# A change to a kernel

A Trainium2 kernel in raw Bass. Each change is traced through the code before it is run; then its result is given, and at the end why.

## The inputs

From the reference program:

~~~python
D_MODEL = 1024
BATCH = 1
SEQ = 128
DEPTH = 1
DEC_BATCH = 1
DEC_SEQ = 512
PAST_LEN = 128
GRID_W = 64
N_FOURIER_GROUPS = 4
FOURIER_GROUP_DIM = 128
D_FOURIER = N_FOURIER_GROUPS * FOURIER_GROUP_DIM
RWKV_HEAD_DIM = 64
D_RWKV = D_MODEL
N_RWKV_HEADS = D_RWKV // RWKV_HEAD_DIM
LORA_W = 64
LORA_A = 64
LORA_G = 128
N_DIR = 2
SHORT_CONV = 3
GN_EPS = 64e-5
N_EXPERTS = 16
CAPACITY_FACTOR = 2
D_EXPERT = 2048
LN_EPS = 1e-5
DEEPNORM_ALPHA = (2.0 * DEPTH) ** 0.25
DEEPNORM_BETA = (8.0 * DEPTH) ** -0.25
IN_WIDTHS = (D_FOURIER, 3 * D_RWKV, N_DIR * LORA_W, N_DIR * LORA_A, LORA_G, D_MODEL, D_MODEL)
D_IN = sum(IN_WIDTHS)
SPLIT_POINTS = tuple(sum(IN_WIDTHS[:i + 1]) for i in range(len(IN_WIDTHS) - 1))
kernel_name = "fnet_rwkv7_ec_moe_diffusion_step"
_drawn_inputs = setup_inputs
def setup_inputs(seed: int = 0) -> dict:
    key = jax.random.key(seed)
    ks = iter(jax.random.split(key, 40))
    nrm = lambda shape, s: jax.random.normal(next(ks), shape, jnp.float32) * s
    D, R, H, N, E, L = D_MODEL, D_RWKV, N_RWKV_HEADS, RWKV_HEAD_DIM, N_EXPERTS, DEPTH
    conv_center = jnp.zeros((SHORT_CONV, 1), jnp.float32).at[SHORT_CONV // 2].set(1.0)
    return {
        "x_prompt": nrm((BATCH, SEQ, D), 1.0),
        "x_sample": nrm((DEC_BATCH, DEC_SEQ, D), 1.0),
        "state_fwd": nrm((DEC_BATCH, L, H, N, N), 0.5),
        "state_bwd": nrm((DEC_BATCH, L, H, N, N), 0.5),
        "c": nrm((DEC_BATCH, D), 1.0),
        "c_ctx": nrm((D,), 1.0),
        "w_ada": nrm((L, D, 6 * D), 0.5 * D ** -0.5),
        "b_ada": nrm((L, 6 * D), 0.02),
        "w_in": nrm((L, D, D_IN), D ** -0.5),
        "conv_w": conv_center + nrm((L, SHORT_CONV, 3 * R), 0.2),
        "w_decay0": jax.random.uniform(next(ks), (L, N_DIR, R), jnp.float32, -6.0, -1.0),
        "w_decay_up": nrm((L, N_DIR, LORA_W, R), 0.1 * LORA_W ** -0.5),
        "a0": nrm((L, N_DIR, R), 0.1),
        "a_up": nrm((L, N_DIR, LORA_A, R), 0.1 * LORA_A ** -0.5),
        "g_up": nrm((L, LORA_G, R), LORA_G ** -0.5),
        "k_k": 0.85 + nrm((L, R), 0.05),
        "k_a": 1.0 + nrm((L, R), 0.05),
        "r_k": nrm((L, H, N), 0.1),
        "gn_g": 1.0 + nrm((L, R), 0.05),
        "gn_b": nrm((L, R), 0.02),
        "w_fo": nrm((L, D_FOURIER, D), D_FOURIER ** -0.5),
        "w_ro": nrm((L, R, D), R ** -0.5),
        "w_out": nrm((L, D, D), DEEPNORM_BETA * D ** -0.5),
        "ln1_g": 1.0 + nrm((L, D), 0.05),
        "ln1_b": nrm((L, D), 0.02),
        "w_router": nrm((L, D, E), D ** -0.5),
        "w_e1": nrm((L, E, D, D_EXPERT), D ** -0.5),
        "w_e3": nrm((L, E, D, D_EXPERT), D ** -0.5),
        "w_e2": nrm((L, E, D_EXPERT, D), DEEPNORM_BETA * D_EXPERT ** -0.5),
        "ln2_g": 1.0 + nrm((L, D), 0.05),
        "ln2_b": nrm((L, D), 0.02),
    }
def setup_inputs(seed=0):
    import zlib
    import numpy as np
    out = dict(_drawn_inputs(seed))
    spreads = {}
    factors = {'state_fwd': 8.0,
     'state_bwd': 8.0,
     'w_decay_up': 7.616,
     'gn_g': 27.6,
     'gn_b': 64.0,
     'ln1_b': 2.833,
     'ln2_b': 2.772}
    for name, (base, spread) in spreads.items():
        noise = np.random.default_rng([zlib.crc32(name.encode()), seed]).standard_normal(out[name].shape)
        drawn = base * np.exp(spread * noise) if base else spread * noise
        out[name] = __import__('jax').numpy.asarray(drawn.astype(out[name].dtype))
    for name, factor in factors.items():
        out[name] = (out[name] * factor).astype(out[name].dtype)
    return out
~~~

## The kernel

This version passes the check below. Parts that the changes do not touch are left out, as marked.

~~~python
from contextlib import ExitStack
import numpy as np
import concourse.bass as bass
from concourse import mybir
F32, F32R, BF16 = mybir.dt.float32, mybir.dt.float32r, mybir.dt.bfloat16
ALU = mybir.AluOpType
ACT = mybir.ActivationFunctionType
P = 128
DM = 1024
KD = DM // P
LAT, CTX = 512, 128
TOK = LAT + CTX
NT = TOK // P
CT = NT - 1
HD = 64
# ... lines 16 to 18 left out
NE = 16
DE = 2048
CAP_L, CAP_C = 2 * LAT // NE, 2 * CTX // NE
CAP = CAP_L + CAP_C
FQ = 4
FW = DE // FQ
LEVELS = 7
DECAY = float(np.exp(-0.5))
ALPHA = float(2.0 ** 0.25)
# ... lines 28 to 57 left out
    c["iota_slot"] = np.tile(np.arange(1, CAP + 1, dtype=np.float32), (P, 1))
# ... lines 59 to 61 left out
def front_phase(nc, d, ident, x, hT, lora):
    CW, CP, NR = 256, 4, 6
    RW = CP * CW
    NL = 3 * P
    with ExitStack() as ctx:
        sb = lambda n, s: ctx.enter_context(nc.sbuf_tensor(n, s, F32))
        sem = lambda n: ctx.enter_context(nc.semaphore(n))
# ... lines 69 to 71 left out
        bias, mod = sb("b_ada_sb", [P, NR, CW]), sb("mod_sb", [P, NR, CW])
# ... lines 73 to 78 left out
        wide = [ctx.enter_context(nc.psum_tensor(f"ps_in{j}", [P, 1024], F32)) for j in range(4)]
# ... lines 80 to 83 left out
        s_mtr, s_mt, s_out = sem("s_modT_tr"), sem("s_modT"), sem("s_mod_out")
        s_w, s_dft = sem("s_w_first"), sem("s_dft")
        s_tr, s_ht = sem("s_x_tr"), [sem("s_hT_dve"), sem("s_hT_act")]
# ... lines 87 to 168 left out
            def turn_x(k):
                if k >= 3:
                    pe.wait_ge(s_ht[(k - 3) % 2], (k - 3) // 2 + 1)
                for t in range(NT):
                    if k == 0:
                        pe.wait_ge(s_x[t], 16)
                    last = pe.transpose(wide[k % 3][:, t * P:(t + 1) * P], x[:, t, k * P:(k + 1) * P], ident[:, :])
                last.then_inc(s_tr, 1)
# ... lines 177 to 257 left out
def scan_phase(nc, d, ident, hT, lora, spare):
    NG, NPROB = NT, 4
    ORDER = [0, 3, 1, 2, 4]
    POS = {g: n for n, g in enumerate(ORDER)}
    GROUPS, CHUNKS, BANKS = ((0, 2), (2, 4), (4, 5)), (slice(0, 4, 3), slice(1, 3, 1), slice(4, 5, 1)), ((0, 1), (2, 3), (4, 5))
# ... lines 263 to 267 left out
    HALVES = (slice(0, HD), slice(HD, P))
# ... lines 269 to 275 left out
    with ExitStack() as ctx:
        sb = lambda n, s, dt=F32: ctx.enter_context(nc.sbuf_tensor(n, s, dt))
        sem = lambda n: ctx.enter_context(nc.semaphore(n))
# ... lines 279 to 287 left out
        sg = [sb(f"sg{n}", [P, TOK]) for n in range(2)]
        rate = [sb(f"rate{n}", [P, TOK]) for n in range(2)]
        G, e1, e2 = sb("G_T", [P, TOK]), sb("e1_T", [P, TOK]), sb("e2_T", [P, TOK])
        AR = [[sb(f"AR{m}{n}", [P, NT, 2, P]) for n in range(2)] for m in range(2)]
        K = [sb(f"K{n}", [P, TOK]) for n in range(2)]
        B = [sb(f"B{n}", [P, TOK]) for n in range(2)]
# ... lines 294 to 298 left out
        TT, M = [spare[:, n * NG * NPROB * P:(n + 1) * NG * NPROB * P].rearrange("p (g q n) -> p g q n", g=NG, q=NPROB)
# ... lines 300 to 320 left out
        s_turn, s_kk, s_pe_turn = sem("s_turn"), sem("s_kk"), sem("s_pe_turn")
# ... lines 322 to 334 left out
        s_mu, s_yc, s_ysq, s_g, s_gs, s_var, s_vare, s_std, s_yg, s_ygo = (
            sem("s_mean_mm"), sem("s_y_centred"), sem("s_y_sq"), sem("s_g_mm"), sem("s_g_sb"), sem("s_var_mm"),
            sem("s_var_eps"), sem("s_std"), sem("s_yg"), sem("s_yg_out"))
        block = ctx.enter_context(nc.Block())
        rows = [("conv_w", 0, 0, 72), ("w_decay0", 1, 0, 16), ("a0", 1, 16, 16), ("k_k", 1, 32, 8), ("k_a", 1, 40, 8),
                ("r_k", 1, 48, 8), ("gn_g", 1, 56, 8), ("gn_b", 1, 64, 8)]
# ... lines 341 to 581 left out
        def _(pe):
# ... lines 583 to 710 left out
            def part(i, m, n, kind):
                at, k = i * 2 * NT + 2 * CHAIN.index(n), CHAIN.index(n) - 1
                for dr in range(2):
# ... lines 714 to 716 left out
                    if kind == "X":
                        if c != CT:
                            pe.wait_ge(s_sp, i * 2 * CT + 2 * n + dr + 1)
                        for h in range(2):
                            cs = slice(h * HD, (h + 1) * HD)
                            last = pe.matmul(X[:, cs], NRR[:, p0 + h, 0, :], Vt[m][:, c, cs], start=(c == CT or h == 0), stop=(c == CT),
                                             skip_group_check=True)
# ... lines 724 to 726 left out
                    if kind == "U":
                        pe.wait_ge(s_xs, at + dr + 1)
                        for h in range(2):
                            cs = slice(h * HD, (h + 1) * HD)
# ... lines 731 to 736 left out
            def output(m, c):
                Y = F[0][:, c * P:(c + 1) * P]
                for dr in range(2):
                    for h in range(2):
                        p, cs = NPROB * POS[c] + 2 * dr + h, slice(h * HD, (h + 1) * HD)
                        pe.matmul(Y[cs, :], U(dr, c)[:, cs], NRR[:, p, 2, :], start=(dr == 0), stop=False, skip_group_check=True)
                        last = pe.matmul(Y[cs, :], Vt[m][:, c, cs], NRR[:, p, 1, :], start=False, stop=(c == CT and dr == 1),
                                         skip_group_check=True)
                if c != CT:
                    for dr in range(2):
                        last = pe.matmul(Y, Sp(dr, c), AR[m][dr][:, c, 1, :], start=False, stop=(dr == 1), skip_group_check=True)
                return last
            def body(i, m, first, last):
# ... lines 750 to 789 left out
                for dr in range(2):
                    last_ = pe.transpose(bank(5)[:, dr * P:(dr + 1) * P], Sctx[dr][:, :], ident[:, :])
# ... lines 792 to 799 left out
        def _(v):
# ... lines 801 to 839 left out
            def operands(i, m, dr, which):
                for n in which:
                    e = (e1, e2)[(3 * dr + n) % 2]
                    v.wait_ge(s_e, 6 * i + 3 * dr + n + 1)
                    if n == 0:
                        ins = v.tensor_tensor(AR[m][dr][:, :, 1, :], chunks(r), chunks(e), ALU.mult)
                    elif n == 1:
                        ins = v.scalar_tensor_tensor(AR[m][dr][:, :, 0, :], chunks(kk), -1.0, chunks(e), ALU.mult, ALU.mult)
                    else:
                        v.tensor_tensor(K[dr][:, :], K[dr][:, :], e[:, :], ALU.mult)
                        ins = v.tensor_tensor(B[dr][:, :], rate[dr][:, :], e[:, :], ALU.mult)
# ... lines 851 to 853 left out
            def front(n, i, m):
                if n in (J_R, J_K, J_V):
# ... lines 856 to 865 left out
                    for c0, c1 in wide:
                        ins = v.scalar_tensor_tensor(dst[:, c0:c1 - 1], ps[:, c0 + 1:c1], cur[m][:, C_CONV2 + n:C_CONV2 + n + 1],
# ... lines 868 to 914 left out
            def masks(i, n):
                g = ORDER[n]
                for dr in range(2):
                    for h in range(2):
                        p = NPROB * n + 2 * dr + h
                        src = b_pair(p)
# ... lines 921 to 926 left out
            def state(i, m, n):
                for dr in range(2):
# ... lines 929 to 931 left out
                    for h in range(2):
                        hs = slice(h * HD, (h + 1) * HD)
                        src, e = b_chain(dr, c)[hs, 2 * P + h * HD:2 * P + (h + 1) * HD], eT[m][hs, dr, 0, c:c + 1]
                        if c == CT:
                            ins = v.tensor_scalar(Sctx[dr][hs, hs], src, e, None, ALU.mult)
# ... lines 937 to 943 left out
            def body(i, m, first, last):
# ... lines 945 to 950 left out
                for rd in range(TOP):
                    for b in range(NGR):
# ... lines 953 to 955 left out
                        if rd < TOP - 1:
                            v.wait_ge(s_dtt, i * NS + n + 1)
                            if rd < TOP - 2:
                                v.tensor_tensor(wide_of(TD, b), wide_of(TD, b), ps_of(b_z(b), b), ALU.add).then_inc(s_tt, 1)
                            else:
                                for hs in HALVES:
                                    ins = v.tensor_tensor(TT[hs, CHUNKS[b], :, hs], wide_of(TD, b)[hs], ps_of(b_z(b), b)[hs], ALU.add)
                                ins.then_inc(s_tt, 1)
                            v.wait_ge(s_dt, i * ND + n + 1)
                            v.tensor_tensor(wide_of(T, b), wide_of(T, b), ps_of(b_dt(b), b), ALU.add).then_inc(s_t, 1)
# ... lines 966 to 972 left out
def merge_phase(nc, d, ident, hT, x1, h2, affT, posT):
    G1, SH2, SC2 = 2 * DM, 3 * DM, 4 * DM
    with ExitStack() as ctx:
        sb = lambda n, s: ctx.enter_context(nc.sbuf_tensor(n, s, F32))
        sem = lambda n: ctx.enter_context(nc.semaphore(n))
# ... lines 978 to 994 left out
        s_w, s_wo, s_vec, s_x = [sem("s_w_merge0"), sem("s_w_merge1")], sem("s_w_out"), sem("s_vec"), sem("s_x_again")
# ... lines 996 to 1006 left out
        def _(sp):
            def load(i, j):
                for n, (src, col) in enumerate(w_src):
                    sp.dma_start(w[j][n][:, :, :], src[:, :, bass.ds(col + (2 * i + j) * P, P)]).then_inc(s_w[j], 16)
# ... lines 1011 to 1016 left out
            for t in range(NT):
                src = d["x_sample"][0, t * P:(t + 1) * P, :] if t < CT else d["x_prompt"][0]
                sp.dma_start(x1[:, t, :], src).then_inc(s_x, 16)
            for j in range(2):
                for dst, col in ((g1b, G1), (sc2, SC2), (sh2, SH2)):
                    sp.dma_start(dst[j][:, :], d["mod"][j:j + 1, col:col + DM].to_broadcast([P, DM])).then_inc(s_vec, 16)
            sp.dma_start(lng[:, :], d["ln1_g"].to_broadcast([P, DM])).then_inc(s_vec, 16)
            sp.dma_start(lnb[:, :], d["ln1_b"].to_broadcast([P, DM])).then_inc(s_vec, 16)
# ... lines 1025 to 1028 left out
            for t in range(NT):
                sp.wait_ge(s_h2, t + 1)
                sp.dma_start(d["x1"][t * P:(t + 1) * P, :], x1[:, t, :]).then_inc(s_x1, 16)
                sp.dma_start(d["h2"][t * P:(t + 1) * P, :], h2[:, t, :]).then_inc(s_x1, 16)
            sp.wait_ge(s_x1, 2 * 16 * NT)
        @block.scalar
        def _(act):
            with act.Fori(0, KD // 2) as i:
                for j in range(2):
                    act.wait_ge(s_mt, 2 * i + j + 1)
                    for n in range(2):
                        act.wait_ge(s_mm, 8 * i + 4 * j + n + 1)
                        act.activation(gate[n][:, :], F[n][:, 0:TOK], ACT.Sigmoid).then_inc(s_gate, 1)
# ... lines 1042 to 1044 left out
            for t in range(NT):
# ... lines 1046 to 1048 left out
                act.activation(h2T[t % 2][:, :, :], F[t % 2][:, :].rearrange("p (k n) -> p k n", k=KD), ACT.Copy).then_inc(s_h2s, 1)
# ... lines 1050 to 1054 left out
        def _(pe):
            with pe.Fori(0, KD // 2) as i:
                for j in range(2):
                    pe.wait_ge(s_w[j], 64 * i + 64)
# ... lines 1059 to 1097 left out
        def _(v):
            v.sem_inc(s_mt, 1)
            with v.Fori(0, KD // 2) as i:
                for j in range(2):
# ... lines 1102 to 1106 left out
                    v.tensor_tensor(mT[:, bass.ds(2 * i + j, 1), :].rearrange("p a n -> p (a n)"), gate[0][:, :], gate[1][:, :],
                                    ALU.add).then_inc(s_mt, 1)
            v.wait_ge(s_vec, 16 * 8)
            v.wait_ge(s_x, 16 * NT)
            for j in range(2):
                v.tensor_scalar(sc2[j][:, :], sc2[j][:, :], 1.0, None, ALU.add)
            for t in range(NT):
                j = t // CT
                y = h2[:, t, :]
# ... lines 1116 to 1118 left out
                v.scalar_tensor_tensor(x1[:, t, :], x1[:, t, :], ALPHA, y, ALU.mult, ALU.add)
# ... lines 1120 to 1125 left out
                v.tensor_scalar(mv[:, 2:3], mv[:, 1:2], LN_EPS, None, ALU.add).then_inc(s_st, 1)
# ... lines 1127 to 1129 left out
                v.tensor_scalar(x1[:, t, :], x1[:, t, :], mv[:, 0:1], mv[:, 3:4], ALU.subtract, ALU.mult)
# ... lines 1131 to 1133 left out
                v.tensor_tensor(x1[:, t, :], x1[:, t, :], lnb[:, :], ALU.add)
# ... lines 1135 to 1137 left out
                v.tensor_tensor(y, y, sh2[j][:, :], ALU.add).then_inc(s_h2, 1)
            for t in range(NT):
                if t == 0:
                    v.wait_ge(s_lg, NT)
                v.tensor_reduce(sm[:, 2:3], F[2][:, t * NE:(t + 1) * NE], mybir.AxisListType.X, ALU.max)
                v.drain()
                v.tensor_scalar(sm[:, 0:1], sm[:, 2:3], -1.0, None, ALU.mult).then_inc(s_mx, 1)
                v.wait_ge(s_ex, t + 1)
                v.reciprocal(sm[:, 3:4], sm[:, 1:2])
                v.drain()
                v.tensor_scalar(affT[:, t, 0:NE], affT[:, t, 0:NE], sm[:, 3:4], None, ALU.mult)
            v.drain().then_inc(s_af, 1)
            v.wait_ge(s_at, 1)
            v.memset(ones[:, :], 1.0)
            v.tensor_copy(work[:, :], F[3][0:NE, 0:TOK])
            v.drain()
            for c0, c1, cap in ((0, LAT, CAP_L), (LAT, TOK, CAP_C)):
                for _ in range(cap // 8):
                    v.max(top8[:, :], work[:, c0:c1])
                    v.drain()
                    v.match_replace(work[:, c0:c1], top8[:, :], work[:, c0:c1], -1.0)
                    v.drain()
            v.tensor_scalar(mask[:, :], work[:, :], 0.0, None, ALU.is_lt)
            v.drain()
            for c0, c1 in ((0, LAT), (LAT, TOK)):
                v.tensor_tensor_scan(pos[:, c0:c1], ones[:, c0:c1], mask[:, c0:c1], float(CAP_L if c0 else 0), ALU.mult, ALU.add)
            v.drain()
            v.tensor_tensor(pos[:, :], pos[:, :], mask[:, :], ALU.mult).then_inc(s_pos, 1)
            v.wait_ge(s_pt, 1)
# ... lines 1167 to 1245 stand in the diff
            sp.wait_ge(s_ln2, 32)
            for j in range(2):
# ... lines 1248 to 1304 stand in the diff
                if not last:
# ... lines 1306 to 1314 stand in the diff
        def _(pe):
            def slots(n):
                pe.wait_ge(s_sel, n + 1)
# ... lines 1318 to 1325 stand in the diff
                if h == 0:
                    pe.wait_ge(s_xg[j], 16 * n + 16)
                if m == 0:
                    pe.wait_ge(s_ids, n + 1)
                else:
                    pe.wait_ge(s_xt, 4 * n + m)
# ... lines 1332 to 1460 stand in the diff
    with ExitStack() as ctx:
        sb = lambda n, s, dt=F32: ctx.enter_context(nc.sbuf_tensor(n, s, dt))
        sem = lambda n: ctx.enter_context(nc.semaphore(n))
        x = sb("x_summed", [P, NT, DM])
        stats, mv = sb("ln2_stats", [P, NT, 2, 6]), sb("ln2_mv", [P, NT, 4])
        s_x = [sem(f"s_x_summed{t}") for t in range(NT)]
        s_st, s_sd, s_rs, s_sc = sem("s_ln2_var"), sem("s_ln2_std"), sem("s_ln2_root"), sem("s_ln2_scaled")
        s_fin, s_out = [sem(f"s_final{t}") for t in range(NT)], sem("s_final_out")
        block = ctx.enter_context(nc.Block())
        @block.sync
        def _(sp):
            for t in range(NT):
                sp.dma_start(x[:, t, :], d["x1"][t * P:(t + 1) * P, :]).then_inc(s_x[t], 16)
            for t in (0, 2, 1, 4, 3):
                sp.wait_ge(s_fin[t], 1)
                dst = d["y_sample"][0, t * P:(t + 1) * P, :] if t < CT else d["y_prompt"][0]
                sp.dma_start(dst, x[:, t, :]).then_inc(s_out, 16)
            sp.wait_ge(s_out, 16 * NT)
        @block.scalar
        def _(act):
            for t in range(NT):
                act.wait_ge(s_st, t + 1)
                act.activation(mv[:, t, 2:3], mv[:, t, 2:3], ACT.Sqrt).then_inc(s_sd, 1)
                if t in ASIDE:
                    act.wait_ge(s_rs, t + 1)
                    act.activation(x[:, t, :], x[:, t, :], ACT.Copy, scale=mv[:, t, 3:4]).then_inc(s_sc, 1)
        @block.gpsimd
        def _(g_):
            for n, t in enumerate(ASIDE):
                g_.wait_ge(s_sc, n + 1)
                g_.tensor_tensor(x[:, t, :], x[:, t, :], lnb[:, :], ALU.add).then_inc(s_fin[t], 1)
        @block.vector
        def _(v):
            for t in range(NT):
# ... lines 1495 to 1500 left out
                v.tensor_scalar(mv[:, t, 2:3], mv[:, t, 1:2], EPS, None, ALU.add).then_inc(s_st, 1)
                v.scalar_tensor_tensor(x[:, t, :], x[:, t, :], mv[:, t, 0:1], lng[:, :], ALU.subtract, ALU.mult)
# ... lines 1503 to 1505 left out
                if t not in ASIDE:
                    v.scalar_tensor_tensor(x[:, t, :], x[:, t, :], mv[:, t, 3:4], lnb[:, :], ALU.mult, ALU.add).then_inc(s_fin[t], 1)
def layer(nc, d):
    sb = lambda ctx, n, s: ctx.enter_context(nc.sbuf_tensor(n, s, F32))
    with ExitStack() as whole:
        ident = sb(whole, "ident_sb", [P, P])
        h_both = sb(whole, "h_both", [P, KD * TOK])
        hT = h_both[:, :].rearrange("p (k t) -> p k t", k=KD)
        h2 = h_both[:, :].rearrange("p (t n) -> p t n", t=NT)
        affT, posT = sb(whole, "affT", [P, NT, NE]), sb(whole, "posT", [P, NT, NE])
        with ExitStack() as mixer:
            x1 = sb(mixer, "x1", [P, NT, DM])
            with ExitStack() as lo:
                lora = [sb(lo, f"lora{n}", [P, TOK]) for n in range(3)]
                first = nc.free_semaphores[0]
                front_phase(nc, d, ident, x1, hT, lora)
                nc.sync.sem_clear(range(first, nc.free_semaphores[0]))
                scan_phase(nc, d, ident, hT, lora, x1[:, :, :].rearrange("p t n -> p (t n)"))
            merge_phase(nc, d, ident, hT, x1, h2, affT, posT)
        with ExitStack() as late:
            ln2 = [sb(late, f"x_gathered{j}", [P, DM]) for j in range(2)]
# ... lines 1527 to 1533 left out
def kernel(**inputs):
# ... lines 1535 to 1542 left out
    for name, shape in OUTPUTS:
        d[name] = nc.dram_tensor(f"out_{name}", shape, F32, kind="ExternalOutput").ap()
    d["mod"] = nc.dram_tensor("mod_scratch", (2, 6 * DM), F32).ap()
# ... lines 1546 to 1548 left out
    d["h2"] = nc.dram_tensor("h2_scratch", (TOK, DM), F32).ap()
# ... lines 1550 to 1552 left out
~~~

## The check

Each version is built for the chip and then run in the instruction-level simulator with its race detector on. The run must end, and the outputs must be finite and agree with the reference within bounds. A version can fail by a data race, a semaphore race, a deadlock, NaN or inf, wrong values, a read of memory that it has not written, or a refusal by the build. The simulator fills memory that was never written with NaN and refuses most reads of bytes that still belong to an earlier tile. The race detector takes semaphore waits and drains, with what follows from them, as order. Queue order serves between TensorE's matmuls and transposes, except in the row-tile case below; on another engine it does not order a compute instruction's write after an earlier compute instruction's read, whatever the distance. It also counts as data races, when nothing orders them, two engines on one PSUM bank and 32-partition quadrant, reads included; two matmuls from different row tiles of one tiling mode into one bank and quadrant; and two Pool instructions in which different Q7 cores both read or both write the same 16 partitions, the cores being counted from each operand's start partition. A wait on an engine's compute instruction covers its earlier compute instructions. Most reads of SBUF or PSUM bytes last written under another tensor's name are refused, padding included.

## Change 1, to the kernel above

~~~diff
--- before.py
+++ after.py
@@ -1167,79 +1167,87 @@
             v.tensor_copy(posT[:, :, 0:NE], F[2][:, 512:512 + NT * NE].rearrange("p (t e) -> p t e", t=NT))
 def expert_phase(nc, d, ident, affT, posT, spare):
     G2 = 5 * DM
-    NST, FK, NR = 2 * FQ, FW // P, NE // 2
+    NR, HF, KQ = NE // 2, 2, 4
+    FH, FK = DE // HF, DE // HF // P
+    NBUF, STEP, ROUND = 8, 6, 24
     W1, W3, W2 = range(3)
+    A, B = slice(0, CAP_L), slice(CAP_L, CAP)
+    GRP = [slice(32 * g, 32 * g + CAP_C) for g in range(4)]
+    UP, DOWN = slice(HD, P), slice(0, HD)
     with ExitStack() as ctx:
         sb = lambda n, s, dt=F32: ctx.enter_context(nc.sbuf_tensor(n, s, dt))
         sem = lambda n: ctx.enter_context(nc.semaphore(n))
-        pair = lambda n, s: [sb(f"{n}_{x}", s, F32R) for x in ("hi", "lo")]
-        shape = [[P, KD, FW], [P, KD, FW], [P, FK, DM]]
-        with ExitStack() as landing:
-            raw = [[landing.enter_context(nc.sbuf_tensor(f"w{n}_raw{j}", sh, F32)) for j in range(2)] for n, sh in zip((1, 3, 2), shape)]
-        low_of = [[sb(f"w{n}_lo{j}", sh, F32R) for j in range(2)] for n, sh in zip((1, 3, 2), shape)]
-        high_of = [sb(f"w{n}_hi", sh, F32R) for n, sh in zip((1, 3, 2), shape)]
+        raw = [sb(f"w_piece{b}", [P, KQ, DM]) for b in range(NBUF)]
         iota, tokid = sb("iota_slot_sb", [P, CAP]), sb("tok_id_sb", [P, NT])
         cur, colv = sb("slot_cur", [P, NT, 2]), sb("gate_tok", [P, NT, 2, 2])
         sel_l, sel_c = sb("sel_lat", [P, CT, 2, CAP_L]), sb("sel_ctx", [P, 2, CAP_C])
-        xT = [pair(f"xT{j}", [P, KD, CAP]) for j in range(2)]
+        xT = [sb(f"xT{j}", [P, KD, CAP]) for j in range(2)]
         slot_tok = [sb(f"slot_tok{j}", [CAP, 1], mybir.dt.uint32) for j in range(2)]
+        row = [sb(f"row_out{j}", [CAP, 1], mybir.dt.uint32) for j in range(2)]
         xg = [t[0:CAP, :] for t in spare]
-        gt = [sb(f"gate_slot{j}", [CAP, 2]) for j in range(2)]
-        gN = sb("gate_slot_next", [CAP, 2])
-        hs = [sb(f"hidden{j}", [CAP, FW]) for j in range(2)]
-        hT = pair("hiddenT", [P, FK, CAP])
-        ye = [sb(f"ye{j}", [CAP, DM + 2]) for j in range(2)]
+        gt, gN = [[sb(f"{n}{j}", [CAP, 2]) for j in range(2)] for n in ("gate_slot", "gate_slot_next")]
         g2row = sb("gate2_slot", [CAP, DM])
-        row = [sb(f"row_out{j}", [CAP, 1], mybir.dt.uint32) for j in range(2)]
-        psH = [ctx.enter_context(nc.psum_tensor(f"ps_h{j}", [P, 1024], F32)) for j in range(2)]
-        psY = ctx.enter_context(nc.psum_tensor("ps_y", [P, 1024], F32))
-        psT = ctx.enter_context(nc.psum_tensor("ps_t", [P, 512], F32))
+        sg, sgB = sb("sigmoid_lat", [P, FH]), sb("sigmoid_ctx", [P, 512])
+        hid, hidB = sb("hidden_lat", [CAP_L, FH]), sb("hidden_ctx", [HD, 512])
+        hT = sb("hiddenT", [P, FK, CAP])
+        ye = [sb(f"ye{j}", [CAP, DM]) for j in range(2)]
+        psA = ctx.enter_context(nc.psum_tensor("ps_h_lat", [P, FH], F32))
+        psB = ctx.enter_context(nc.psum_tensor("ps_h_ctx", [P, 512], F32))
+        psT = ctx.enter_context(nc.psum_tensor("ps_t", [P, 1024], F32))
+        psY = ctx.enter_context(nc.psum_tensor("ps_y_lat", [P, 512], F32))
+        psYB = ctx.enter_context(nc.psum_tensor("ps_y_ctx", [P, 512], F32))
         psG = ctx.enter_context(nc.psum_tensor("ps_gather", [P, 512], F32))
-        s_raw = [[sem(f"s_w{n}_landed{j}") for j in range(2)] for n in (1, 3, 2)]
-        s_hi, s_lo = [[sem(f"s_w{n}_{x}") for n in (1, 3, 2)] for x in ("hi", "split")]
-        s_used = [sem("s_w1_used"), sem("s_w3_used"), sem("s_w2_used")]
+        s_raw, s_used = [sem(f"s_piece{b}") for b in range(NBUF)], sem("s_pieces_used")
         s_cst, s_turn, s_fetch, s_g2 = sem("s_moe_const"), sem("s_load_turn"), sem("s_fetch_turn"), sem("s_gate2")
         s_sel, s_id, s_ids, s_xtr, s_xt = sem("s_sel"), sem("s_slot_mm"), sem("s_slot_tok"), sem("s_x_turned"), sem("s_xT")
         s_xg = [sem("s_x_gathered0"), sem("s_x_gathered1")]
-        s_sg, s_hh, s_tr, s_hth, s_ht, s_ye = (sem("s_sigmoid"), sem("s_hidden"), sem("s_hidden_tr"),
-                                               sem("s_hiddenT_hi"), sem("s_hiddenT"), sem("s_ye"))
+        s_sg, s_hh, s_tr, s_ht = sem("s_sigmoid"), sem("s_hidden"), sem("s_hidden_tr"), sem("s_hiddenT")
+        s_yc, s_ye, s_pe_turn = sem("s_y_copied"), sem("s_ye"), sem("s_pe_turn2")
         s_out, s_ln2 = [sem("s_ye_out0"), sem("s_ye_out1")], sem("s_ln2_vec")
         block = ctx.enter_context(nc.Block())
         views = [d["w_e1"][0].rearrange("e (k p) f -> p e k f", p=P), d["w_e3"][0].rearrange("e (k p) f -> p e k f", p=P),
                  d["w_e2"][0].rearrange("e (f p) n -> p e f n", p=P)]
         KH = KD // 2
+        at_zero = lambda i: isinstance(i, int) and i == 0
+        tfv = psT[:, :].rearrange("p (b n) -> p b n", b=2)[:, :, 0:FK // 2 * CAP].rearrange("p b (f c) -> p b f c", c=CAP)
         def rounds(eng, body):
             body(0, True, False)
             with eng.Fori(1, NR - 1) as i:
                 body(i, False, False)
             body(NR - 1, False, True)
+        def landed(eng, i, p):
+            b = p % NBUF
+            eng.wait_ge(s_raw[b], 16 * (3 * i + p // NBUF + 1 - (b in (4, 5))))
         @block.sync
         def _(sp):
-            sp.dma_start(iota[:, :], d["iota_slot"]).then_inc(s_cst, 16)
-            sp.dma_start(tokid[:, :], d["tok_id"]).then_inc(s_cst, 16)
-            for j, (r0, r1) in enumerate(((0, CAP_L), (CAP_L, CAP))):
-                sp.dma_start(g2row[r0:r1, :], d["mod"][j:j + 1, G2:G2 + DM].to_broadcast([r1 - r0, DM])).then_inc(s_g2, 16)
-            def load(w, i, s):
-                e = bass.ds(2 * i + s // FQ, 1)
-                q = s % FQ
-                src = views[w][:, e, :, q * FW:(q + 1) * FW] if w != W2 else views[w][:, e, q * FK:(q + 1) * FK, :]
-                sp.dma_start(raw[w][s % 2][:, :, :], src.rearrange("p a k f -> p (a k) f")).then_inc(s_raw[w][s % 2], 16)
+            def load(i, p):
+                s, n = divmod(p, STEP)
+                if n < 4:
+                    e, hf, w = 2 * i + s // 2, s % 2, (W1, W3)[n % 2]
+                    src = views[w][:, bass.ds(e, 1), n // 2 * KQ:(n // 2 + 1) * KQ, hf * FH:(hf + 1) * FH]
+                else:
+                    e, hf = (2 * i - 1, 1) if s == 0 else (2 * i + (s - 1) // 2, (s - 1) % 2)
+                    f0 = hf * FK + (n - 4) * KQ
+                    src = views[W2][:, bass.ds(e, 1), f0:f0 + KQ, :]
+                sp.dma_start(raw[p % NBUF][:, :, :], src.rearrange("p a k f -> p (a k) f")).then_inc(s_raw[p % NBUF], 16)
+            def consts():
+                sp.dma_start(iota[:, :], d["iota_slot"]).then_inc(s_cst, 16)
+                sp.dma_start(tokid[:, :], d["tok_id"]).then_inc(s_cst, 16)
+                for j, rows in enumerate((A, B)):
+                    sp.dma_start(g2row[rows, :], d["mod"][j:j + 1, G2:G2 + DM].to_broadcast([rows.stop - rows.start, DM])).then_inc(s_g2, 16)
             def body(i, first, last):
-                for s in range(NST):
-                    if not (last and s >= NST - 2):
-                        for w in (W1, W3):
-                            sp.wait_ge(s_used[w], NST * i + s + 1)
-                            load(w, i + (s + 2) // NST, (s + 2) % NST)
-                    if not (first and s == 0) and not (last and s == NST - 1):
-                        sp.wait_ge(s_used[W2], NST * i + s)
+                for p in range(ROUND):
+                    if first and p in (4, 5):
+                        continue
+                    if not first or p >= NBUF:
+                        sp.wait_ge(s_used, ROUND * i + p - NBUF + 1)
                         sp.sem_inc(s_turn, 1)
-                        load(W2, i + (s + 1) // NST, (s + 1) % NST)
-            for s in range(2):
-                load(W1, 0, s)
-                load(W3, 0, s)
-            for s in range(2):
-                load(W2, 0, s)
+                    load(i, p)
+            consts()
             rounds(sp, body)
+            for p in (4, 5):
+                sp.wait_ge(s_used, ROUND * NR + p - NBUF + 1)
+                load(NR, p)
             sp.wait_ge(s_xt, 4 * NR)
             for t, name in zip(spare, ("ln2_g", "ln2_b")):
                 sp.dma_start(t[:, :], d[name].to_broadcast([P, DM])).then_inc(s_ln2, 16)
@@ -1248,57 +1256,53 @@
                 sp.wait_ge(s_out[j], 16 * NR)
         @block.scalar
         def _(act):
-            def high(w, i, s):
-                act.wait_ge(s_raw[w][s % 2], 16 * (NST // 2 * i + s // 2) + 16)
-                if not (isinstance(i, int) and NST * i + s == 0):
-                    act.wait_ge(s_used[w], NST * i + s)
-                act.activation(high_of[w][:, :, :], raw[w][s % 2][:, :, :], ACT.Copy).then_inc(s_hi[w], 1)
-            def gated(i, j):
-                act.wait_ge(s_used[W2], NST * i + (j + 1) * FQ)
-                if not (isinstance(i, int) and i == 0):
+            def turned_h(i, s):
+                act.wait_ge(s_tr, 4 * i + s + 1)
+                act.activation(hT[:, :, :].rearrange("p (b f) c -> p b f c", b=2), tfv, ACT.Copy).then_inc(s_ht, 1)
+            def sigmoid(i, s):
+                act.wait_ge(s_used, ROUND * i + STEP * s + 4)
+                act.activation(sg[UP, :], psA[UP, :], ACT.Sigmoid)
+                for g in (2, 3):
+                    ins = act.activation(sgB[GRP[g], :], psB[GRP[g], :], ACT.Sigmoid)
+                ins.then_inc(s_sg, 1)
+            def copied(i, j):
+                act.wait_ge(s_used, ROUND * i + (12 if j == 0 else 24) + STEP)
+                if not at_zero(i):
                     act.wait_ge(s_out[j], 16 * i)
-                act.activation(ye[j][:, DM:DM + 2], gt[j][:, :], ACT.Copy)
-                act.activation(ye[j][:, 0:DM], psY[0:CAP, :], ACT.Copy, scale=gt[j][:, 0:1]).then_inc(s_ye, 1)
+                act.activation(ye[j][A, 0:512], psY[DOWN, :], ACT.Copy)
+                act.activation(ye[j][A, 512:DM], psY[UP, :], ACT.Copy)
+                for g in range(4):
+                    ins = act.activation(ye[j][B, g * 256:(g + 1) * 256], psYB[GRP[g], 0:256], ACT.Copy)
+                ins.then_inc(s_yc, 1)
             def body(i, first, last):
-                for s in range(NST):
-                    more = not (last and s == NST - 1)
-                    if more:
-                        high(W1, i, s + 1)
-                    act.wait_ge(s_used[W3], NST * i + s + 1)
-                    act.wait_ge(s_tr, NST * i + s + 1)
-                    act.activation(hs[s % 2][:, :], psH[s % 2][0:CAP, 0:FW], ACT.Sigmoid).then_inc(s_sg, 1)
-                    if more:
-                        high(W3, i, s + 1)
+                for s in range(4):
+                    if s:
+                        turned_h(i, s - 1)
+                    elif not first:
+                        turned_h(i - 1, 3)
+                    sigmoid(i, s)
                     if s == 0 and not first:
-                        gated(i - 1, 1)
-                    if s == FQ:
-                        gated(i, 0)
-                    high(W2, i, s)
-                    act.wait_ge(s_tr, NST * i + s + 3)
-                    act.activation(hT[0][:, :, :], psT[:, 0:FK * CAP].rearrange("p (f c) -> p f c", c=CAP), ACT.Copy).then_inc(s_hth, 1)
-            high(W1, 0, 0)
-            high(W3, 0, 0)
+                        copied(i - 1, 1)
+                    if s == 2:
+                        copied(i, 0)
             rounds(act, body)
-            gated(NR - 1, 1)
+            turned_h(NR - 1, 3)
+            copied(NR - 1, 1)
         @block.gpsimd
         def _(g_):
             def fetch(n):
                 g_.wait_ge(s_ids, n + 1)
                 g_.sem_inc(s_fetch, 1)
                 for j in range(2):
-                    g_.indirect_dma_start(out=xg[j][:, :], out_offset=None, in_=d["h2"],
+                    g_.indirect_dma_start(out=xg[j], out_offset=None, in_=d["h2"],
                                           in_offset=bass.IndirectOffsetOnAxis(ap=slot_tok[j][:, 0:1], axis=0)).then_inc(s_xg[j], 16)
             def add_rows(i, j):
-                g_.wait_ge(s_ye, 2 * i + j + 2)
-                g_.sem_inc(s_fetch, 1)
-                g_.tensor_copy(row[j][:, :], ye[j][:, DM + 1:DM + 2])
-                g_.tensor_tensor(ye[j][:, 0:DM], ye[j][:, 0:DM], g2row[:, :], ALU.mult)
-                g_.drain()
-                if j == 1 or not (isinstance(i, int) and i == 0):
+                g_.wait_ge(s_ye, 2 * i + j + 1)
+                if j == 1 or not at_zero(i):
                     g_.wait_ge(s_out[1 - j], 16 * i + 16 * j)
                 g_.sem_inc(s_fetch, 1)
                 g_.indirect_dma_start(out=d["x1"], out_offset=bass.IndirectOffsetOnAxis(ap=row[j][:, 0:1], axis=0),
-                                      in_=ye[j][:, 0:DM], in_offset=None, compute_op=ALU.add).then_inc(s_out[j], 16)
+                                      in_=ye[j][:, :], in_offset=None, compute_op=ALU.add).then_inc(s_out[j], 16)
             def body(i, first, last):
                 if not first:
                     add_rows(i - 1, 1)
@@ -1306,9 +1310,6 @@
                     fetch(i + 1)
                 add_rows(i, 0)
             fetch(0)
-            g_.wait_ge(s_g2, 32)
-            g_.tensor_scalar(g2row[:, :], g2row[:, :], 1.0 / ALPHA, None, ALU.mult)
-            g_.drain()
             rounds(g_, body)
             add_rows(NR - 1, 1)
         @block.tensor
@@ -1318,8 +1319,8 @@
                 for j in range(2):
                     o = KH * CAP + 2 * j
                     for t in range(CT):
-                        pe.matmul(psG[0:CAP_L, o:o + 2], sel_l[:, t, j, :], colv[:, t, j, :], start=(t == 0), stop=(t == CT - 1))
-                    last = pe.matmul(psG[CAP_L:CAP, o:o + 2], sel_c[:, j, :], colv[:, CT, j, :], start=True, stop=True)
+                        pe.matmul(psG[A, o:o + 2], sel_l[:, t, j, :], colv[:, t, j, :], start=(t == 0), stop=(t == CT - 1))
+                    last = pe.matmul(psG[B, o:o + 2], sel_c[:, j, :], colv[:, CT, j, :], start=True, stop=True)
                 last.then_inc(s_id, 1)
             def turn_x(n, m):
                 j, h = m // 2, m % 2
@@ -1332,129 +1333,154 @@
                 for k in range(KH):
                     last = pe.transpose(psG[:, k * CAP:(k + 1) * CAP], xg[j][:, (h * KH + k) * P:(h * KH + k + 1) * P], ident[0:CAP, 0:CAP])
                 last.then_inc(s_xtr, 1)
-            def split_product(out, x, w, k, ks, first, last_):
-                pe.matmul(out, x[0][:, k, :], w[0][:, k, ks], start=first, stop=False, skip_group_check=True)
-                pe.matmul(out, x[0][:, k, :], w[1][:, k, ks], start=False, stop=False, skip_group_check=True)
-                return pe.matmul(out, x[1][:, k, :], w[0][:, k, ks], start=False, stop=last_, skip_group_check=True)
-            def hidden(w, i, s):
-                pe.wait_ge(s_lo[w], NST * i + s + 1)
-                if w == W1:
-                    pe.wait_ge(s_hh, NST * i + s + 1)
-                    if s == 0:
-                        pe.wait_ge(s_xt, 4 * i + 2)
-                    if s == FQ:
-                        pe.wait_ge(s_xt, 4 * i + 4)
-                out = psH[s % 2][0:CAP, 0:FW] if w == W1 else psH[s % 2][0:CAP, FW:2 * FW]
-                for k in range(KD):
-                    last = split_product(out, xT[s // FQ], (high_of[w], low_of[w][s % 2][:, :, :]), k, slice(0, FW), k == 0, k == KD - 1)
-                last.then_inc(s_used[w], 1)
+            def hidden(i, s, kh):
+                p, x = STEP * s + 2 * kh, xT[s // 2]
+                if kh == 0:
+                    if s % 2 == 0:
+                        pe.wait_ge(s_xt, 4 * i + s + 2)
+                    if s or not at_zero(i):
+                        pe.wait_ge(s_hh, 4 * i + s)
+                landed(pe, i, p)
+                landed(pe, i, p + 1)
+                pe.sem_inc(s_pe_turn, 1)
+                w1, w3 = raw[p % NBUF], raw[(p + 1) % NBUF]
+                for q in range(KQ):
+                    k = KQ * kh + q
+                    for c in range(2):
+                        cs = slice(c * 512, (c + 1) * 512)
+                        for rows, w in ((DOWN, w3), (UP, w1)):
+                            pe.matmul(psA[rows, cs], x[:, k, A], w[:, q, cs], start=(k == 0), stop=(k == KD - 1))
+                for q in range(KQ):
+                    k = KQ * kh + q
+                    for g in range(4):
+                        w, c = (w3, w1)[g // 2], g % 2
+                        last = pe.matmul(psB[GRP[g], :], x[:, k, B], w[:, q, c * 512:(c + 1) * 512], start=(k == 0), stop=(k == KD - 1), skip_group_check=True)
+                last.then_inc(s_used, 2)
             def turn(i, s):
-                pe.wait_ge(s_hh, NST * i + s + 3)
-                pe.wait_ge(s_ht, NST * i + s + 1)
+                pe.wait_ge(s_hh, 4 * i + s + 1)
+                pe.sem_inc(s_pe_turn, 1)
                 for f in range(FK):
-                    last = pe.transpose(psT[:, f * CAP:(f + 1) * CAP], hs[s % 2][:, f * P:(f + 1) * P], ident[0:CAP, 0:CAP])
+                    pe.transpose(tfv[:, f // 4, f % 4, A], hid[:, f * P:(f + 1) * P], ident[0:CAP_L, 0:CAP_L])
+                for f in range(FK):
+                    rows = GRP[f // 4]
+                    last = pe.transpose(tfv[:, f // 4, f % 4, B], hidB[rows, f % 4 * P:(f % 4 + 1) * P], ident[rows, rows])
                 last.then_inc(s_tr, 1)
             def output(i, s):
-                pe.wait_ge(s_ht, NST * i + s + 2)
-                pe.wait_ge(s_lo[W2], NST * i + s + 1)
-                if s % FQ == 0:
-                    pe.wait_ge(s_ye, 2 * i + s // FQ + 1)
-                for f in range(FK):
-                    for n in range(2):
-                        last = split_product(psY[0:CAP, n * 512:(n + 1) * 512], hT, (high_of[W2], low_of[W2][s % 2][:, :, :]), f, slice(n * 512, (n + 1) * 512),
-                                             s % FQ == 0 and f == 0, s % FQ == FQ - 1 and f == FK - 1)
-                last.then_inc(s_used[W2], 1)
+                p = STEP * (s + 1) + 4
+                hf, n = s % 2, 2 * i + s // 2
+                pe.wait_ge(s_ht, 4 * i + s + 1)
+                if hf == 0 and (s or not at_zero(i)):
+                    pe.wait_ge(s_yc, n)
+                for a in range(2):
+                    if s == 3:
+                        landed(pe, i + 1, p - ROUND + a)
+                    else:
+                        landed(pe, i, p + a)
+                    pe.sem_inc(s_pe_turn, 1)
+                    w = raw[(p + a) % NBUF]
+                    for q in range(KQ):
+                        f = KQ * a + q
+                        first, last_ = hf == 0 and f == 0, hf == 1 and f == FK - 1
+                        for c, rows in enumerate((DOWN, UP)):
+                            pe.matmul(psY[rows, :], hT[:, f, A], w[:, q, c * 512:(c + 1) * 512], start=first, stop=last_)
+                    for q in range(KQ):
+                        f = KQ * a + q
+                        first, last_ = hf == 0 and f == 0, hf == 1 and f == FK - 1
+                        for g in range(4):
+                            last = pe.matmul(psYB[GRP[g], 0:256], hT[:, f, B], w[:, q, g * 256:(g + 1) * 256], start=first, stop=last_)
+                    last.then_inc(s_used, 1)
             def body(i, first, last):
-                for s in range(NST):
-                    before = (i, s - 1) if s else None if first else (i - 1, NST - 1)
-                    hidden(W1, i, s)
-                    if before:
-                        turn(*before)
-                    hidden(W3, i, s)
-                    if s == FQ and not last:
-                        slots(i + 1)
+                for s in range(4):
+                    prev = (i, s - 1) if s else None if first else (i - 1, 3)
+                    hidden(i, s, 0)
+                    if prev:
+                        turn(*prev)
                     if s < 2:
                         turn_x(i, 2 + s)
-                    if s >= NST - 2 and not last:
-                        turn_x(i + 1, s - NST + 2)
-                    if before:
-                        output(*before)
+                    if s == 2 and not last:
+                        slots(i + 1)
+                    if s == 3 and not last:
+                        turn_x(i + 1, 0)
+                    hidden(i, s, 1)
+                    if s == 3 and not last:
+                        turn_x(i + 1, 1)
+                    if prev:
+                        output(*prev)
+                    else:
+                        pe.sem_inc(s_used, 2)
             slots(0)
             for m in range(2):
                 turn_x(0, m)
             rounds(pe, body)
-            turn(NR - 1, NST - 1)
-            output(NR - 1, NST - 1)
+            turn(NR - 1, 3)
+            output(NR - 1, 3)
         @block.vector
         def _(v):
-            def low(w, i, s):
-                v.wait_ge(s_hi[w], NST * i + s + 1)
-                v.tensor_tensor(low_of[w][s % 2][:, :, :], raw[w][s % 2][:, :, :], high_of[w][:, :, :], ALU.subtract).then_inc(s_lo[w], 1)
             def select(n):
                 v.tensor_copy(cur[:, :, :], posT[:, :, bass.ds(2 * n, 2)])
                 v.tensor_copy(colv[:, :, :, 0], affT[:, :, bass.ds(2 * n, 2)])
                 v.drain()
                 v.tensor_tensor(sel_l[:, :, :, :].rearrange("p t e c -> p (t e) c"),
-                                iota[:, 0:CAP_L].unsqueeze(1).broadcast_to([P, 2 * CT, CAP_L]),
+                                iota[:, A].unsqueeze(1).broadcast_to([P, 2 * CT, CAP_L]),
                                 cur[:, 0:CT, :].rearrange("p t e -> p (t e)").unsqueeze(2).broadcast_to([P, 2 * CT, CAP_L]), ALU.is_equal)
-                v.tensor_tensor(sel_c[:, :, :], iota[:, CAP_L:CAP].unsqueeze(1).broadcast_to([P, 2, CAP_C]),
+                v.tensor_tensor(sel_c[:, :, :], iota[:, B].unsqueeze(1).broadcast_to([P, 2, CAP_C]),
                                 cur[:, CT, :].unsqueeze(2).broadcast_to([P, 2, CAP_C]), ALU.is_equal).then_inc(s_sel, 1)
             def chosen(n):
                 v.wait_ge(s_id, n + 1)
                 ids = [psG[0:CAP, KH * CAP + 2 * j:KH * CAP + 2 * j + 2] for j in range(2)]
-                if not isinstance(n, int) or n > 0:
-                    v.wait_ge(s_ye, 2 * n)
-                v.tensor_copy(slot_tok[0][:, :], ids[0][:, 1:2])
-                v.tensor_copy(slot_tok[1][:, :], ids[1][:, 1:2])
-                v.tensor_copy(gt[0][:, :], ids[0])
-                v.tensor_copy(gN[:, :], ids[1]).then_inc(s_ids, 1)
+                for j in range(2):
+                    v.tensor_copy(slot_tok[j][:, :], ids[j][:, 1:2])
+                    ins = v.tensor_copy(gN[j][:, :], ids[j])
+                ins.then_inc(s_ids, 1)
             def turned(n, m):
                 j, h = m // 2, m % 2
                 v.wait_ge(s_xtr, 4 * n + m + 1)
-                ks, src = slice(h * KH, (h + 1) * KH), psG[:, 0:KH * CAP].rearrange("p (k c) -> p k c", c=CAP)
-                v.tensor_copy(xT[j][0][:, ks, :], src)
-                v.drain()
-                v.tensor_tensor(xT[j][1][:, ks, :], src, xT[j][0][:, ks, :], ALU.subtract).then_inc(s_xt, 1)
+                v.tensor_copy(xT[j][:, h * KH:(h + 1) * KH, :], psG[:, 0:KH * CAP].rearrange("p (k c) -> p k c", c=CAP)).then_inc(s_xt, 1)
+            def gate_up(i, s):
+                v.wait_ge(s_sg, 4 * i + s + 1)
+                v.tensor_tensor(hid[:, :], sg[UP, :], psA[UP, :], ALU.mult)
+                for c in range(2):
+                    v.tensor_tensor(hidB[GRP[c], :], sgB[GRP[2 + c], :], psB[GRP[2 + c], :], ALU.mult)
+                v.drain()
+                v.tensor_tensor(hid[:, :], hid[:, :], psA[DOWN, :], ALU.mult)
+                for c in range(2):
+                    ins = v.tensor_tensor(hidB[GRP[c], :], hidB[GRP[c], :], psB[GRP[c], :], ALU.mult)
+                ins.then_inc(s_hh, 1)
+            def gated(i, j):
+                v.wait_ge(s_yc, 2 * i + j + 1)
+                v.tensor_copy(row[j][:, :], gt[j][:, 1:2])
+                v.scalar_tensor_tensor(ye[j][:, :], ye[j][:, :], gt[j][:, 0:1], g2row[:, :], ALU.mult, ALU.mult).then_inc(s_ye, 1)
             def body(i, first, last):
-                for s in range(NST):
-                    more = not (last and s == NST - 1)
-                    if more:
-                        low(W1, i, s + 1)
-                    if s == 2:
-                        v.wait_ge(s_ye, 2 * i + 1)
-                        v.tensor_copy(gt[1][:, :], gN[:, :])
-                    if s == FQ - 1 and not last:
-                        select(i + 1)
-                    v.wait_ge(s_sg, NST * i + s + 1)
-                    v.tensor_tensor(hs[s % 2][:, :], hs[s % 2][:, :], psH[s % 2][0:CAP, 0:FW], ALU.mult)
-                    v.drain()
-                    v.tensor_tensor(hs[s % 2][:, :], hs[s % 2][:, :], psH[s % 2][0:CAP, FW:2 * FW], ALU.mult).then_inc(s_hh, 1)
-                    if more:
-                        low(W3, i, s + 1)
-                    if s == FQ and not last:
-                        chosen(i + 1)
+                for s in range(4):
                     if s < 2:
                         turned(i, 2 + s)
-                    if s >= NST - 2 and not last:
-                        turned(i + 1, s - NST + 2)
-                    low(W2, i, s)
-                    v.wait_ge(s_hth, NST * i + s + 1)
-                    v.tensor_tensor(hT[1][:, :, :], psT[:, 0:FK * CAP].rearrange("p (f c) -> p f c", c=CAP), hT[0][:, :, :],
-                                    ALU.subtract).then_inc(s_ht, 1)
+                    if s == 1:
+                        for j in range(2):
+                            v.tensor_copy(gt[j][:, :], gN[j][:, :])
+                        if not last:
+                            select(i + 1)
+                    if s == 2 and not last:
+                        chosen(i + 1)
+                    if s == 3 and not last:
+                        turned(i + 1, 0)
+                    gate_up(i, s)
+                    if s == 3 and not last:
+                        turned(i + 1, 1)
+                    if s == 0 and not first:
+                        gated(i - 1, 1)
+                    if s == 2:
+                        gated(i, 0)
             v.wait_ge(s_cst, 32)
             for j in range(2):
                 v.tensor_copy(colv[:, :, j, 1], tokid[:, :])
-            v.sem_inc(s_hh, 2)
-            v.sem_inc(s_tr, 2)
-            v.sem_inc(s_ht, 1)
-            v.sem_inc(s_ye, 1)
             select(0)
             chosen(0)
+            v.wait_ge(s_g2, 32)
+            v.tensor_scalar(g2row[:, :], g2row[:, :], 1.0 / ALPHA, None, ALU.mult)
             for m in range(2):
                 turned(0, m)
-            low(W1, 0, 0)
-            low(W3, 0, 0)
             rounds(v, body)
+            gated(NR - 1, 1)
 def combine_phase(nc, d, lng, lnb):
     EPS = LN_EPS / (ALPHA * ALPHA)
     ASIDE = (1, 3)
~~~

### Trace

1. Hunks in order.
 - Allocation: eight `raw` pieces `[P, 4, 1024]` replace split weights; `gt`, `gN`, `hid`, `hidB`, `sg`, `sgB`, `hT` and PSUM `psA`, `psB`, `psT`, `psY`, `psYB` are new or resized; one `s_used` counts pieces.
 - Sync: 24 pieces a round through `s_piece{b}`.
 - Scalar: `turned_h`, `sigmoid`, `copied`.
 - Pool: `row` copy and `g2row` product move away; `add_rows` waits `s_ye` 2i+j+1.
 - Tensor: column-tiled `hidden`, `turn`, `output`, a bare `pe.sem_inc(s_used, 2)`.
 - Vector: `gate_up`, `gated`, `gt` copied from `gN` at s == 1; the `s_ye` waits and the drain in `turned` are removed.

2. Space. `raw` is 8 × 16384 = 131072 B. Hidden and sigmoid buffers 12288, `hT` 2560, `ye` 8192, `g2row` 4096, `xT` 5120, small ones about 2.7 KB. `h_both`, `ident`, `affT`, `posT` add about 21.6 KB, `spare` 8192. The total is about 191 KiB, well under 208. PSUM: 2+1+2+1+1+1 = 8 banks, exactly full.

3. Do the pieces match their consumers? `hidden(i, s, kh)` takes p = 6s+2kh for w1 and p+1 for w3; `load` gives `(W1, W3)[n % 2]` and k chunk n//2. `output(0, 0)` takes p = 10, 11; `load` at s = 1, n = 4 gives e = 0, hf = 0. `output(i, 3)` takes p = 28, loaded as p = 4 of round i+1 with e = 2i+1, hf = 1. Both names meet in buffer 4, since 24 % 8 = 0.

4. Landing counts. Buffer 4 at i = 0, p = 12: 16·(0+1+1−1) = 16, its first load, because p = 4 is skipped. At i = 1, p = 4: 48, the third load. Buffers other than 4 and 5 get three per round. Each reload waits for consumption, so two DMAs never fill one count together.

5. Tensor writes. `psA[DOWN]` and `psA[UP]` lie in quadrants 0–1 and 2–3, so each start clears its own bits, as the Trainium skill's PSUM page states for a bank × quadrant. The four `GRP` starts are 0, 32, 64, 96, one quadrant each. `psYB` lacks `skip_group_check` where `psB` has it, but each quadrant still holds one group. In `turn`, the 16-row transposes at row tile 32 go to bank 1 only and those at tile 0 to bank 0; the 64-row ones use another tiling mode. Nothing printed conflicts here.

6. Hidden path. `sigmoid` waits `24i+6s+4`; `gate_up` waits `s_sg`; the next `hidden` waits `s_hh` 4i+s. `psA` and `psB` therefore pass from Tensor to Scalar to Vector and back. `hid` is rewritten only after the next `hidden(…, 1)`, which follows `turn` on the queue. `psT` is rewritten after `s_hh` of the next s, which follows `turned_h` through `s_sg`. `hT` is rewritten after a `turn` that follows the earlier `output`. Ordered.

7. Gather path. `slots(i+1)` waits `s_sel`, incremented by `select` after `turned(i, 3)`, so `psG` is free. `chosen(i+1)` follows `s_id`, after `turn_x` saw both `s_xg`, so `slot_tok` is free of its DMA. `xg` is refetched only after `s_ids`. `row[j]` and `ye[j]` are rewritten after `s_out[j]` through `copied`. `g2row` is scaled after `s_g2` ≥ 32, with drains before its first use.

8. The bare increment. In round 0, s = 0, counts are 2, then 2 on the last matmul of `hidden(0, 0, 1)`, then `pe.sem_inc(s_used, 2)`. The skill's PSUM page says a sequencer increment waits for dispatch of earlier instructions and not their completion. Could `act.wait_ge(s_used, 4)` be met by 2+2 early? By that statement it could. Whether the simulator lets this increment overtake is not shown, so this is a possible fault.

9. Vector's own reuse of `gt`. The round i order at s = 0 ends with `gated(i - 1, 1)`, which reads `gt[1][:, 0:1]` and `gt[1][:, 1:2]`. At s = 1 come `turned(i, 3)` and `v.tensor_copy(gt[j][:, :], gN[j][:, :])`, which writes `gt[1]`. What orders the write after the read? There is no drain in `gated`, and `turned` lost its own. The only wait is `v.wait_ge(s_xtr, 4i+4)`. On Tensor, `turn_x(i, 3)` follows `s_xt` 4i+3 (from `turned(i, 2)`) and `s_hh` 4i+1 (from `gate_up(i, 0)`); both come before `gated`. `s_ye` of `gated` is waited on only by Pool, whose `s_out` goes to Scalar's later `copied(i, 1)`. The chain never returns to Vector in time. Under the check's rule, queue order does not put a Vector write after an earlier read. With i = 1, `gated(0, 1)` reads `gt[1]` and the s = 1 copy writes it unordered: a data race.

10. Is `gt[0]` the same? `gated(i-1, 0)` runs at s = 2 of the previous round, and the drain in the next `gate_up` closes it. `gN` is read at s = 1 and rewritten in `chosen` at s = 2, with the drain of `gate_up(i, 1)` between. Only `gt[1]` is exposed.

11. The tail. `copied(i, j)` waits `ROUND * i + 24 + STEP` for j = 1. Inside the loop `output(i, 3)` follows four counts of the next round's `hidden`, giving 24(i+1)+6, which fits. For i = 7 the epilogue is `turn(NR - 1, 3)` and `output(NR - 1, 3)` only. Eight rounds give 192, plus 2 = 194. The wait wants 168+30 = 198. Nothing else increments `s_used`, so Scalar stops there, `s_yc` never reaches 16, and `gated(7, 1)` and `add_rows(7, 1)` never run. A hang is certain if the run gets that far.

12. Sync's last waits on `s_used` are 192+4−7 = 189 and 190, both met, so the tail loads themselves arrive.

13. Weighing. The hang at `s_used` 198 comes only in the last epilogue. The unordered reuse of `gt[1]` is met in round 1 on every schedule, since it depends on missing order and not on timing. The bare increment in round 0 might be flagged even earlier as a semaphore race, but that rests on unshown simulator behaviour. The forecast is a data race on `gt[1]`, with the hang waiting behind it.

Verdict before the run: it fails with a data race (chance of passing: 2 in 100).

### Result

The version failed with a semaphore race.

~~~text
SemaphoreRace: PE (I-10325) increments semaphore 226:s_pieces_used from 4 to 6 and is not ordered after SP (I-9660)'s wait for it >= 1, which can be met by PE (I-10283) (incremented it to 2) and also by this update: on hardware the wait may pass after either.
~~~

## Trying a fix

Step 8 found it: PE I-10325, 4 to 6, is `pe.sem_inc(s_used, 2)`; PE I-10283 closes `hidden(0, 0, 0)`; SP I-9660 waits at p = 8. The two skipped pieces must be counted by a completing matmul, so the last one of `hidden(0, 0, 1)` should carry them.

~~~diff
--- before.py
+++ after.py
@@ -1267,5 +1267,6 @@
                 ins.then_inc(s_sg, 1)
             def copied(i, j):
-                act.wait_ge(s_used, ROUND * i + (12 if j == 0 else 24) + STEP)
+                tail = isinstance(i, int) and i == NR - 1 and j == 1
+                act.wait_ge(s_used, ROUND * i + (12 if j == 0 else 24) + (2 if tail else STEP))
                 if not at_zero(i):
                     act.wait_ge(s_out[j], 16 * i)
@@ -1356,5 +1357,5 @@
                         w, c = (w3, w1)[g // 2], g % 2
                         last = pe.matmul(psB[GRP[g], :], x[:, k, B], w[:, q, c * 512:(c + 1) * 512], start=(k == 0), stop=(k == KD - 1), skip_group_check=True)
-                last.then_inc(s_used, 2)
+                last.then_inc(s_used, 4 if at_zero(i) and s == 0 and kh == 1 else 2)
             def turn(i, s):
                 pe.wait_ge(s_hh, 4 * i + s + 1)
@@ -1407,6 +1408,4 @@
                     if prev:
                         output(*prev)
-                    else:
-                        pe.sem_inc(s_used, 2)
             slots(0)
             for m in range(2):
@@ -1456,4 +1455,5 @@
                         turned(i, 2 + s)
                     if s == 1:
+                        v.drain()
                         for j in range(2):
                             v.tensor_copy(gt[j][:, :], gN[j][:, :])
~~~

Every `s_used` increment now rides a matmul, in completion order. Round 0 goes 2, then 6, so the totals of 192 after the rounds and 194 after the tail stay. `copied(7, 1)` therefore waits for 194 instead of the unreachable 198 of step 11, and a drain closes step 9's reuse of `gt[1]`. Remaining risks are the interleaved `psYB` groups without `skip_group_check` and the transposes from different row tiles. Chance of passing: 77 in 100.

The patched version passed the check.

The run confirms that the patched version passes the check; it was not run on a chip. The patch cures the fault and gives up no part of the change. "must be counted" is too strong: the skipped counts could be dropped and the later waits lowered by two. The drain before the `gt` copy and the wait for 194 were not tested alone.

## Why change 1 failed

An increment that a wait did not count is safe when it is ordered after the wait, or after the increments that the wait counted. The bare one was neither: by the Trainium skill's PSUM page, the sequencer waits only for dispatch of earlier instructions, so its increment is no completion signal. Before the change, each `s_used[w]` was raised only by `then_inc` on a last matmul.

A chip could be harmed (not run). Scalar's wait for 4 can be met by 2 + 2 while `hidden(0, 0, 1)` is in flight, so it could read unfinished `psA` or `psB` and collide with Tensor on a bank. SP's waits for 3 and 4, at p = 10 and 11, can be met the same way, and those loads could overwrite `raw[2]` and `raw[3]` while `hidden(0, 0, 1)` reads them. The reported wait, SP's for 1, would pass early only if the bare increment overtook the last matmul of `hidden(0, 0, 0)`, with 4 transposes and 32 matmuls between them; whether that can happen is less clear.

The trace in hindsight. Step 8 reached the right line and rule, but tried only `act.wait_ge(s_used, 4)` and left it as "a possible fault". It never set the increment against SP's `sp.wait_ge(s_used, ROUND * i + p - NBUF + 1)`, which is 1 at p = 8. Step 13 saw that a semaphore race might be flagged first, yet forecast the round 1 fault. Step 6 also closed "Ordered" on the same Scalar wait that step 8 then opened. Step 4's "Each reload waits for consumption" fails for p = 10 and 11 in round 0; its landing counts stand, since Tensor waits for pieces 2 and 3 to land before the bare increment. Step 1 lists `gt` as new or resized, but its two buffers are as before.

Step 9's `gt[1]` reuse is supported by the code under the check's rule on Vector writes after reads, though no run reported it. The patched version puts a drain before the copy, which orders the write. Step 11's count holds: round 0 gives 22 plus the bare 2, seven rounds give 168 and the tail 2, making 194 against 198. The patched version still counts 194 and waits for 194 in the tail, so that hang is gone.

To carry over. When a bare `sem_inc` pads a counter that other instructions raise on completion, list every wait on that semaphore, on each engine, that the padding could meet before those instructions finish. Then recount the last wait against the true total.
